# A change to a kernel

A Trainium2 kernel in Tile for eight cores. Each change is traced through the code before it is run; then its result is given, and at the end why.

## The inputs

From the reference program:

~~~python
D_MODEL = 1024
BATCH = 1
SEQ = 512
DEPTH = 1
CHUNK = 64
D_MIX = D_MODEL
HEAD_DIM = 64
ATT_HEADS = (D_MIX // 2) // HEAD_DIM
ATT_KV_HEADS = 2
ATT_GROUP = ATT_HEADS // ATT_KV_HEADS
D_ATT = ATT_HEADS * HEAD_DIM
D_KV = ATT_KV_HEADS * HEAD_DIM
WINDOW = 128
WINDOW_CHUNKS = WINDOW // CHUNK
ROPE_THETA = 10000.0
D_LRU = D_MIX - D_ATT
LRU_BLOCKS = 8
LRU_BLOCK_DIM = D_LRU // LRU_BLOCKS
CONV_WIDTH = 4
LRU_C = 8.0
D_IN_PROJ = D_ATT + 2 * D_KV + 2 * D_LRU
MEM_TOKENS = 256
MEM_HEADS = 4
MEM_HEAD_DIM = D_MODEL // MEM_HEADS
N_GROUPS = 4
EXPERTS_PER_GROUP = 4
N_EXPERTS = N_GROUPS * EXPERTS_PER_GROUP
TOP_K = 2
D_EXPERT = D_MODEL // 2
DEEPNORM_ALPHA = (2.0 * DEPTH) ** 0.25
DEEPNORM_BETA = (8.0 * DEPTH) ** -0.25
LN_EPS = 1e-5
NEG_INF = -1e30
kernel_name = "hybrid_swa_sink_rglru_hmoe_deepnorm"
~~~

The reference program's inputs, by name, type and shape, before any split over the cores:

~~~text
x: bfloat16 [1, 512, 1024]
mem: bfloat16 [1, 256, 1024]
ln_in_g: bfloat16 [1024]
ln_in_b: bfloat16 [1024]
w_in: bfloat16 [1, 1024, 1792]
attn_sink: bfloat16 [1, 8]
conv_w: bfloat16 [1, 4, 512]
conv_b: bfloat16 [1, 512]
w_rgate: bfloat16 [1, 8, 64, 64]
b_rgate: bfloat16 [1, 512]
w_igate: bfloat16 [1, 8, 64, 64]
b_igate: bfloat16 [1, 512]
lru_lambda: bfloat16 [1, 512]
norm_attn_g: bfloat16 [1, 512]
norm_lru_g: bfloat16 [1, 512]
w_out: bfloat16 [1, 1024, 1024]
ln1_g: bfloat16 [1, 1024]
ln1_b: bfloat16 [1, 1024]
wq_mem: bfloat16 [1, 1024, 1024]
wk_mem: bfloat16 [1, 1024, 1024]
wv_mem: bfloat16 [1, 1024, 1024]
wo_mem: bfloat16 [1, 1024, 1024]
ln2_g: bfloat16 [1, 1024]
ln2_b: bfloat16 [1, 1024]
w_router_group: bfloat16 [1, 1024, 4]
b_router_group: bfloat16 [1, 4]
w_router_expert: bfloat16 [1, 4, 1024, 4]
b_router_expert: bfloat16 [1, 4, 4]
w_gate_e: bfloat16 [1, 16, 1024, 512]
w_up_e: bfloat16 [1, 16, 1024, 512]
w_down_e: bfloat16 [1, 16, 512, 1024]
ln3_g: bfloat16 [1, 1024]
ln3_b: bfloat16 [1, 1024]
~~~

## The kernel

This version passes the check below. Parts that the changes do not touch are left out, as marked.

~~~python
import numpy as np
from concourse import mybir
import concourse.bass as bass
F32 = mybir.dt.float32
BF = mybir.dt.bfloat16
I32 = mybir.dt.int32
FH = mybir.dt.float16
AF = mybir.ActivationFunctionType
ALU = mybir.AluOpType
AX = mybir.AxisListType
ALPHA = 2.0 ** 0.25
EPS = 1e-5
C8 = ("core_a", "core_b", "hbm")
RG = [list(range(8))]
def input_shard_spec():
    return {
        "conv_w": (None, None, C8),
        "conv_b": (None, C8),
        "w_rgate": (None, C8, None, None),
        "b_rgate": (None, C8),
        "w_igate": (None, C8, None, None),
        "b_igate": (None, C8),
# ... lines 23 to 26 left out
    }
def _consts():
    ident = np.eye(128, dtype=np.float32)
    msk = np.zeros((128, 2), np.float32)
# ... lines 31 to 38 left out
    ut[:64] = np.triu(np.ones((64, 64)), 1)
    io = np.broadcast_to(np.arange(1, 65, dtype=np.float32), (128, 64))
    b = np.ascontiguousarray(np.concatenate([cos, sin, ut, io], axis=1))
    return a, b
def kernel(tc, ins, outs):
    nc = tc.nc
    V, S, G, T, SP = nc.vector, nc.scalar, nc.gpsimd, nc.tensor, nc.sync
# ... lines 46 to 48 left out
    cstb_d = nc.inline_tensor(cbn, "cstb_tab")
    def tt(eng, o, a, b, op):
        eng.tensor_tensor(out=o, in0=a, in1=b, op=op)
    with tc.sbuf_pool(name="sb", bufs=1) as sb:
        cur = [sb]
        def til(shape, dt, name):
            return cur[0].tile(shape, dt, name=name)
        def ptil(shape, dt, name):
            return sb.tile(shape, dt, name=name)
        stage1 = tc.sbuf_pool(name="sb1", bufs=1)
        pid = SP.partition_id()
        cur[0] = stage1.__enter__()
# ... lines 61 to 63 left out
        wsrc = ins["w_in"][0].rearrange("(k p) n -> p k n", p=128)
        csta = ptil([128, 130], F32, "csta")
        cstb = ptil([128, 384], F32, "cstb")
        veca = til([16, 128], BF, "veca")
        S.dma_start(out=csta[:], in_=csta_d[:, :])
        S.dma_start(out=veca[0:8, :], in_=ins["ln_in_g"].rearrange("(k p) -> k p", p=128))
        S.dma_start(out=veca[8:16, :], in_=ins["ln_in_b"].rearrange("(k p) -> k p", p=128))
# ... lines 71 to 82 left out
        rbias = ptil([64, 20], BF, "rbias")
        S.dma_start(out=vecl[0:4, :].rearrange("a (h n) -> a h n", h=2), in_=ins["conv_w"][0].unsqueeze(1).broadcast_to([4, 2, 64]))
        for i, n in enumerate(["conv_b", "b_rgate", "b_igate", "lru_lambda"]):
            S.dma_start(out=vecl[4 + i:5 + i, :].rearrange("a (h n) -> a h n", h=2), in_=ins[n][:, :].unsqueeze(1).broadcast_to([1, 2, 64]))
        S.dma_start(out=sinkb[:], in_=ins["attn_sink"][:, :].broadcast_to([128, 1]))
        for h in range(2):
            G.dma_start(out=wri[64 * h:64 * h + 64, 0, :], in_=ins["w_rgate"][0, 0])
            G.dma_start(out=wri[64 * h:64 * h + 64, 1, :], in_=ins["w_igate"][0, 0])
        G.dma_start(out=vecs[48:56, 0:64], in_=ins["norm_attn_g"][0].rearrange("(k p) -> k p", p=64))
        G.dma_start(out=vecs[48:56, 64:128], in_=ins["norm_lru_g"][0].rearrange("(k p) -> k p", p=64))
        for i, n in enumerate(["ln1_g", "ln1_b", "ln2_g", "ln2_b", "ln3_g", "ln3_b"]):
            G.dma_start(out=vecs[8 * i:8 * i + 8, :], in_=ins[n][0].rearrange("(k p) -> k p", p=128))
        G.dma_start(out=wr[:, :, 0:4], in_=ins["w_router_group"][0].rearrange("(k p) n -> p k n", p=128))
        for g in range(4):
            G.dma_start(out=wr[:, :, 4 + 4 * g:8 + 4 * g], in_=ins["w_router_expert"][0, g].rearrange("(k p) n -> p k n", p=128))
        G.dma_start(out=rbias[:, 0:4], in_=ins["b_router_group"][:, :].broadcast_to([64, 4]))
        G.dma_start(out=rbias[:, 4:20], in_=ins["b_router_expert"][0:1].rearrange("o g e -> o (g e)").broadcast_to([64, 16]))
        xo = til([64, 1024], BF, "xo")
        SP.dma_start(out=cstb[:], in_=cstb_d[:, :])
# ... lines 102 to 110 left out
        SP.dma_start(out=wout[64:128], in_=ins["w_out"][0, 512:1024].rearrange("(k p) n -> p k n", p=64))
        wq = ptil([128, 8, 1024], BF, "wq")
        wo = ptil([128, 8, 1024], BF, "wo")
        wge = ptil([128, 2, 8, 512], BF, "wge")
        wue = ptil([128, 2, 8, 512], BF, "wue")
        wde = ptil([128, 2, 4, 1024], BF, "wde")
        idf = csta[:, 0:128]
        cos = cstb[:, 0:128].rearrange("p (j f) -> p j f", j=4)
        sin = cstb[:, 128:256].rearrange("p (j f) -> p j f", j=4)
        idb = ptil([128, 128], BF, "idb")
        V.tensor_copy(out=idb[:], in_=idf)
        idh = ptil([128, 128], FH, "idh")
        onesb = ptil([128, 128], BF, "onesb")
        onesd = ptil([128, 128], BF, "onesd")
        utri = ptil([64, 64], FH, "utri")
        iot = ptil([64, 64], F32, "iot")
        ones64 = ptil([64, 128], FH, "ones64")
        epst = ptil([128, 1], F32, "epst")
        hf5 = ptil([128, 8], F32, "hf5")
        xl = til([128, 260], F32, "xl")
        ve = til([128, 4, 64], F32, "ve")
        V.memset(epst[:], EPS)
        V.memset(onesb[:], 1.0 / 1024)
        V.memset(onesd[:], 0.0)
        V.memset(onesd[0:64, 0:64], 1.0 / 512)
        V.memset(onesd[64:128, 64:128], 1.0 / 512)
        V.memset(ones64[:], 1.0)
        V.memset(hf5[:, 0:4], 0.5)
        V.memset(hf5[:, 4:8], -0.5)
        V.memset(xl[0:64, 0:4], 0.0)
        V.memset(ve[64:128, 0, :], 0.0)
        vT = ptil([128, 80], F32, "vT")
        ng6 = til([128, 8, 2, 3], BF, "ng6")
        whi = til([128, 8, 320], BF, "whi")
        wlo = til([128, 8, 320], BF, "wlo")
        hi6 = til([6, 320], BF, "hi6")
        cb6 = til([6, 320], BF, "cb6")
        xT = til([128, 8, 512], BF, "xT")
        ms = til([128, 4, 2], F32, "ms")
        t3 = til([128, 4, 3], F32, "t3")
        ms9 = til([128, 4, 3, 3], BF, "ms9")
        rstd = t3[:, :, 2]
        msT = til([6, 512], BF, "msT")
        rstdb = til([128, 512], F32, "rstdb")
        qkv = til([128, 4, 192], F32, "qkv")
        qk = til([128, 4, 2, 64], F32, "qk")
        yT = ptil([128, 512], F32, "yT")
        spc = til([128, 8], F32, "spc")
        kv = ptil([128, 512], FH, "kv")
        kvall = ptil([128, 8, 512], FH, "kvall")
        x0a = ptil([128, 8, 64], F32, "x0a")
        yr = ptil([128, 8, 64], F32, "yr")
        with tc.psum_pool(name="ps1", bufs=1) as ps:
            def pst(shape, dt, name, tag=None, bufs=1):
                return ps.tile(shape, dt, name=name, tag=tag or name, bufs=bufs)
            def xtr(j):
                tp = pst([128, 8, 128], BF, "tp", tag="tp", bufs=2)
                for k in range(8):
                    T.transpose(tp[:, k, :], xs[:, j, 128 * k:128 * k + 128], idb[:])
                V.tensor_copy(out=xT[:, 0:4, 128 * j:128 * j + 128], in_=tp[:, 0:4, :])
                S.copy(xT[:, 4:8, 128 * j:128 * j + 128], tp[:, 4:8, :])
            bst = til([128, 4, 2, 6], F32, "bst")
            def stats(j):
                for h in range(2):
                    V.bn_stats(out=bst[:, j, h, :], in_=xs[:, j, 512 * h:512 * h + 512])
                V.bn_aggr(out=ms[:, j, :], in_=bst[:, j, :, :].rearrange("p a b -> p (a b)"))
            xtr(0)
            vps = pst([128, 16], BF, "vps", tag="small", bufs=2)
            T.transpose(vps[:], veca[:], idb[0:16, 0:16])
            V.tensor_copy(out=vT[:, 0:16], in_=vps[:])
            V.tensor_copy(out=ng6[:], in_=vT[:, 0:16].rearrange("p (t k) -> p k t", t=2).unsqueeze(3).broadcast_to([128, 8, 2, 3]))
            v3p = pst([128, 8], BF, "v3p", tag="small", bufs=2)
            T.transpose(v3p[:], vecl[:], idb[0:8, 0:8])
            V.tensor_copy(out=vT[:, 72:80], in_=v3p[:])
            cw = lambda i: vT[:, 72 + i:73 + i]
            S.activation(spc[:, 0:1], cw(7), AF.Exp, scale=-1.0)
            S.activation(spc[:, 1:2], spc[:, 0:1], AF.Ln, bias=1.0)
            V.tensor_scalar(out=spc[:, 2:3], in0=spc[:, 1:2], scalar1=-4.0, scalar2=None, op0=ALU.mult)
            V.tensor_scalar(out=spc[:, 3:5], in0=vT[:, 77:79], scalar1=0.5, scalar2=None, op0=ALU.mult)
            S.activation(spc[:, 5:6], spc[:, 2:3], AF.Exp)
            stats(0)
            xtr(1)
            stats(1)
            xtr(2)
            xtr(3)
            def wsc(k, a, b, eng):
                if eng is S:
                    S.activation(whi[:, k, a:b], w[:, k, a:b], AF.Copy, scale=vT[:, k:k + 1])
                else:
                    eng.tensor_scalar(out=whi[:, k, a:b], in0=w[:, k, a:b], scalar1=vT[:, k:k + 1], scalar2=None, op0=ALU.mult)
                V.scalar_tensor_tensor(out=wlo[:, k, a:b], in0=w[:, k, a:b], scalar=vT[:, k:k + 1], in1=whi[:, k, a:b], op0=ALU.mult, op1=ALU.subtract)
            gx = pst([128, 512], F32, "gx")
            for k in range(8):
                wsc(k, 192, 320, V)
                T.matmul(gx[:], whi[:, k, 192:320], xT[:, k, :], start=(k == 0), stop=False)
                T.matmul(gx[:], wlo[:, k, 192:320], xT[:, k, :], start=False, stop=False)
            stats(2)
            stats(3)
            for k in range(8):
                wsc(k, 0, 192, S)
            V.tensor_scalar(out=t3[:, :, 0], in0=ms[:, :, 0], scalar1=-1.0, scalar2=None, op0=ALU.mult)
            V.tensor_scalar(out=ms[:, :, 1], in0=ms[:, :, 1], scalar1=EPS, scalar2=None, op0=ALU.add)
            tt(G, t3[:, :, 1], ms[:, :, 1], hf5[:, 0:4], ALU.pow)
            V.reciprocal(out=t3[:, :, 2], in_=t3[:, :, 1])
            V.tensor_copy(out=ms9[:, :, :, 0:2], in_=t3[:].unsqueeze(3).broadcast_to([128, 4, 3, 2]))
            tt(V, ms9[:, :, :, 2], t3[:], ms9[:, :, :, 0], ALU.subtract)
            cps = pst([6, 320], F32, "cps", tag="small", bufs=2)
            for k in range(8):
                T.matmul(cps[:], ng6[:, k].rearrange("p a b -> p (a b)"), w[:, k, :], start=(k == 0), stop=(k == 7))
            S.copy(hi6[:], cps[:])
            V.scalar_tensor_tensor(out=cb6[:], in0=hi6[:], scalar=csta[0:6, 128:129], in1=cps[:], op0=ALU.mult, op1=ALU.add)
            mps = pst([6, 512], F32, "mps", tag="small", bufs=2)
            for j in range(4):
                T.matmul(mps[:, 128 * j:128 * j + 128], ms9[:, j, 0:2, :].rearrange("p a b -> p (a b)"), idb[:], start=True, stop=True)
            S.copy(msT[:], mps[:])
            rps = pst([128, 512], F32, "rps", tag="small", bufs=2)
            for j in range(4):
                T.matmul(rps[:, 128 * j:128 * j + 128], ms9[:, j, 2, 0:1].broadcast_to([128, 128]), idb[:], start=True, stop=False)
                T.matmul(rps[:, 128 * j:128 * j + 128], ms9[:, j, 2, 2:3].broadcast_to([128, 128]), idb[:], start=False, stop=True)
            T.matmul(gx[:], cb6[:, 192:320], msT[:], start=False, stop=True)
            S.copy(rstdb[:], rps[:])
            qp = [pst([128, 2, 192], F32, "qp%d" % j) for j in range(2)]
            def qproj(j):
                o = qp[j // 2][:, j % 2, :]
                for k in range(8):
                    T.matmul(o, xT[:, k, 128 * j:128 * j + 128], whi[:, k, 0:192], start=(k == 0), stop=False)
                    T.matmul(o, xT[:, k, 128 * j:128 * j + 128], wlo[:, k, 0:192], start=False, stop=False)
                T.matmul(o, msT[:, 128 * j:128 * j + 128], cb6[:, 0:192], start=False, stop=True)
                S.activation(qkv[:, j, :], o, AF.Copy, scale=rstd[:, j:j + 1])
            qproj(0)
            qproj(1)
            H = 256
            gs = til([128, H], F32, "gs")
            tt(V, xl[0:64, 4:260], gx[0:64, 0:256], rstdb[0:64, 0:256], ALU.mult)
            tt(V, xl[64:128, 1:260], gx[0:64, 253:512], rstdb[0:64, 253:512], ALU.mult)
            xc = til([128, H], F32, "xc")
            V.tensor_scalar(out=xc[:], in0=xl[:, 1:257], scalar1=cw(0), scalar2=cw(4), op0=ALU.mult, op1=ALU.add)
            for i in range(1, 4):
                V.scalar_tensor_tensor(out=xc[:], in0=xl[:, 1 + i:257 + i], scalar=cw(i), in1=xc[:], op0=ALU.mult, op1=ALU.add)
            xch = til([128, H], FH, "xch")
            xcl = til([128, H], FH, "xcl")
            S.copy(xch[:], xc[:])
            tt(V, xcl[:], xc[:], xch[:], ALU.subtract)
            tt(V, gs[0:64, :], gx[64:128, 0:256], rstdb[64:128, 0:256], ALU.mult)
            tt(V, gs[64:128, :], gx[64:128, 256:512], rstdb[64:128, 256:512], ALU.mult)
            qproj(2)
            rp = pst([128, H], F32, "rp", tag="small", bufs=2)
            ip = pst([128, H], F32, "ip", tag="small", bufs=2)
            for g, dst in enumerate((rp, ip)):
                for h in range(2):
                    q = slice(64 * h, 64 * h + 64)
                    T.matmul(dst[q, :], wri[q, g, :], xch[q, :], start=True, stop=False)
                    T.matmul(dst[q, :], wri[q, g, :], xcl[q, :], start=False, stop=True)
            av = til([128, H], F32, "av")
            S.activation(av[:], rp[:], AF.Tanh, scale=0.5, bias=spc[:, 3:4])
            ti = til([128, H], F32, "ti")
            S.activation(ti[:], ip[:], AF.Tanh, scale=0.5, bias=spc[:, 4:5])
            g2 = til([128, H], F32, "g2")
            S.activation(g2[:], gs[:], AF.Square)
            S.activation(av[:], av[:], AF.Exp, scale=spc[:, 2:3], bias=spc[:, 2:3])
            V.tensor_scalar(out=g2[:], in0=g2[:], scalar1=0.044715, scalar2=1.0, op0=ALU.mult, op1=ALU.add)
            V.scalar_tensor_tensor(out=ti[:], in0=ti[:], scalar=1.0, in1=xc[:], op0=ALU.add, op1=ALU.mult)
            om = til([128, H], F32, "om")
            V.scalar_tensor_tensor(out=om[:], in0=av[:], scalar=-1.0, in1=av[:], op0=ALU.mult, op1=ALU.mult)
            V.tensor_scalar(out=om[:], in0=om[:], scalar1=1.0, scalar2=0.0, op0=ALU.add, op1=ALU.max)
            tt(V, g2[:], g2[:], gs[:], ALU.mult)
            S.activation(g2[:], g2[:], AF.Tanh, scale=0.7978845608028654)
            S.activation(om[:], om[:], AF.Sqrt, scale=0.25)
            S.activation(spc[:, 6:7], om[:, 0:1], AF.Exp)
            qproj(3)
            q4 = qkv[:, :, 0:128].rearrange("p j (h c f) -> p j h c f", h=2, c=2)
            qk5 = qk[:].rearrange("p j h (c f) -> p j h c f", c=2)
            ra = til([128, 4, 2, 32], F32, "ra")
            rb = til([128, 4, 2, 32], F32, "rb")
            qT = til([64, 512], F32, "qT")
            kT = til([64, 512], F32, "kT")
            nsink = til([128, 2], F32, "nsink")
            V.tensor_scalar(out=nsink[:, 0:1], in0=sinkb[:], scalar1=-1.0, scalar2=None, op0=ALU.mult)
            V.tensor_copy(out=nsink[:, 1:2], in_=sinkb[:])
            PT = til([128, 4, 128], F32, "PT")
            def rope(hf):
                js = slice(2 * hf, 2 * hf + 2)
                t1, t2 = q4[:, js, :, 0, :], q4[:, js, :, 1, :]
                o1, o2 = qk5[:, js, :, 0, :], qk5[:, js, :, 1, :]
                cb4 = cos[:, js].unsqueeze(2).broadcast_to([128, 2, 2, 32])
                sb4 = sin[:, js].unsqueeze(2).broadcast_to([128, 2, 2, 32])
                tt(G, rb[:, js], t1, sb4, ALU.mult)
                tt(G, o2, t2, cb4, ALU.mult)
                tt(G, o2, o2, rb[:, js], ALU.add)
                tt(V, ra[:, js], t2, sb4, ALU.mult)
                tt(V, o1, t1, cb4, ALU.mult)
                tt(V, o1, o1, ra[:, js], ALU.subtract)
                G.tensor_copy(out=ve[0:64, js, :], in_=qkv[0:64, js, 128:192])
                if hf:
                    G.tensor_copy(out=ve[64:128, 2:4, :], in_=qkv[64:128, 1:3, 128:192])
                else:
                    G.tensor_copy(out=ve[64:128, 1, :], in_=qkv[64:128, 0, 128:192])
            def heads(hf):
                cs = slice(256 * hf, 256 * hf + 256)
                tr = pst([64, 2, 256], F32, "tr", tag="tr")
                for j in range(2):
                    for i in range(2):
                        T.transpose(tr[:, i, 128 * j:128 * j + 128], qk[:, 2 * hf + j, i, :], idf)
                S.copy(qT[:, cs], tr[:, 0, :])
                V.tensor_copy(out=kT[:, cs], in_=tr[:, 1, :])
            def scores(hf):
                sp = pst([128, 2, 128], F32, "sp", tag="qp%d" % hf)
                if hf == 0:
                    V.memset(sp[0:64, 0, 64:128], -1e30)
                for c in range(4 * hf, 4 * hf + 4):
                    j = c // 2 - 2 * hf
                    qc = qT[:, 64 * c:64 * c + 64]
                    if c % 2:
                        T.matmul(sp[64:128, j, :], qc, kT[:, 64 * c - 64:64 * c + 64], start=True, stop=True)
                    else:
                        T.matmul(sp[0:64, j, 0:64], qc, kT[:, 64 * c:64 * c + 64], start=True, stop=True)
                        if c:
                            T.matmul(sp[0:64, j, 64:128], qc, kT[:, 64 * c - 64:64 * c], start=True, stop=True)
                nm = til([128, 2], F32, "nm%d" % hf)
                V.reduce_max(out=nm[:], in_=sp[:], axis=AX.X)
                V.tensor_scalar(out=nm[:], in0=nm[:], scalar1=-0.125, scalar2=nsink[:, 0:1], op0=ALU.mult, op1=ALU.min)
                pp = til([128, 2, 128], F32, "pp%d" % hf)
                den = til([128, 2], F32, "den%d" % hf)
                es = til([128, 2], F32, "es%d" % hf)
                for j in range(2):
                    S.activation(pp[:, j, :], sp[:, j, :], AF.Exp, scale=0.125, bias=nm[:, j:j + 1], accum_out=den[:, j:j + 1])
                S.activation(es[:], nm[:], AF.Exp, bias=nsink[:, 1:2])
                return pp, den, es
            def probs(hf, st):
                pp, den, es = st
                tt(V, den[:], den[:], es[:], ALU.add)
                V.reciprocal(out=den[:], in_=den[:])
                for j in range(2):
                    V.tensor_scalar(out=pp[:, j, :], in0=pp[:, j, :], scalar1=den[:, j:j + 1], scalar2=None, op0=ALU.mult)
            def pv(hf, st):
                pp = st[0]
                ptp = pst([128, 2, 128], F32, "ptp", tag="tr")
                for j in range(2):
                    T.transpose(ptp[:, j, :], pp[:, j, :], idf)
                S.copy(PT[:, 2 * hf:2 * hf + 2, :], ptp[:])
                yp = pst([64, 256], F32, "yp", tag="qp%d" % hf)
                for c in range(4 * hf, 4 * hf + 4):
                    j = c // 2
                    vv = qkv[:, j, 128:192] if c % 2 else ve[:, j, :]
                    T.matmul(yp[:, 64 * c - 256 * hf:64 * c + 64 - 256 * hf], vv, PT[:, j, 64 * (c % 2):64 * (c % 2) + 64], start=True, stop=True)
                S.copy(yT[0:64, 256 * hf:256 * hf + 256], yp[:])
            memT = til([128, 8, 256], BF, "memT")
            def mtr(k2):
                tp = pst([128, 4, 256], BF, "tpm", tag="tp", bufs=2)
                for kk in range(4):
                    for j in range(2):
                        T.transpose(tp[:, kk, 128 * j:128 * j + 128], mem[:, j, 128 * (4 * k2 + kk):128 * (4 * k2 + kk) + 128], idb[:])
                S.copy(memT[:, 4 * k2:4 * k2 + 4, :], tp[:])
            mtr(0)
            mtr(1)
            rope(0)
            heads(0)
            kvp = pst([128, 512], F32, "kvp", tag="gx")
            for k in range(8):
                T.matmul(kvp[:, 0:256], wk[:, k, :], memT[:, k, :], start=(k == 0), stop=(k == 7))
            for j in range(2):
                for k in range(8):
                    T.matmul(kvp[:, 256 + 128 * j:384 + 128 * j], memT[:, k, 128 * j:128 * j + 128], wv[:, k, :], start=(k == 0), stop=(k == 7))
            S.copy(kv[:], kvp[:])
            with tc.collective(replica_groups=RG, shared_outs=[kvall[:]], sems=1) as cc:
                (rs,) = cc.sems
                inc = cc.remote_dma_broadcast_einops(kvall[:], kv[:], remote_sem=rs, repeat="R p f -> S p R f")
                cc.wait_inc(rs, inc, acquire=[kvall[:]])
            hh = til([128, H], F32, "hh")
            hi = til([128, 1], F32, "hinit")
            V.scalar_tensor_tensor(out=ti[:], in0=ti[:], scalar=1.0, in1=om[:], op0=ALU.mult, op1=ALU.mult)
            V.tensor_tensor_scan(out=hh[0:64, :], data0=av[0:64, :], data1=ti[0:64, :], initial=0.0, op0=ALU.mult, op1=ALU.add)
            V.tensor_copy(out=hi[64:128, :], in_=hh[0:64, 255:256])
            rope(1)
            st0 = scores(0)
            V.tensor_tensor_scan(out=hh[64:128, :], data0=av[64:128, :], data1=ti[64:128, :], initial=hi[64:128, 0:1], op0=ALU.mult, op1=ALU.add)
            heads(1)
            probs(0, st0)
            st1 = scores(1)
            pv(0, st0)
            V.scalar_tensor_tensor(out=g2[:], in0=g2[:], scalar=1.0, in1=gs[:], op0=ALU.add, op1=ALU.mult)
            probs(1, st1)
            pv(1, st1)
            for h in range(2):
                V.scalar_tensor_tensor(out=yT[64:128, 256 * h:256 * h + 256], in0=g2[64 * h:64 * h + 64, :], scalar=0.5, in1=hh[64 * h:64 * h + 64, :], op0=ALU.mult, op1=ALU.mult)
            with tc.collective(replica_groups=RG, shared_outs=[yr[:]], sems=1) as cc:
                (rs,) = cc.sems
                inc = cc.remote_dma_broadcast_einops(yr[:], yT[:].rearrange("p (s f) -> p s f", s=8), remote_sem=rs, rearrange="R p S f -> S p R f")
                cc.wait_inc(rs, inc, acquire=[yr[:]])
            v2p = pst([128, 56], BF, "v2p", tag="tp", bufs=2)
            T.transpose(v2p[:], vecs[:], idb[0:56, 0:56])
            V.tensor_copy(out=vT[:, 16:72], in_=v2p[:])
            bso = til([64, 2, 6], F32, "bso")
            mvo = til([64, 2], F32, "mvo")
            for h in range(2):
                V.bn_stats(out=bso[:, h, :], in_=xo[:, 512 * h:512 * h + 512])
            V.bn_aggr(out=mvo[:], in_=bso[:].rearrange("p a b -> p (a b)"))
            V.tensor_scalar(out=mvo[:, 1:2], in0=mvo[:, 1:2], scalar1=EPS, scalar2=None, op0=ALU.add)
            tt(G, mvo[:, 1:2], mvo[:, 1:2], hf5[0:64, 4:5], ALU.pow)
            xh = til([64, 1024], F32, "xh")
            V.tensor_scalar(out=xh[:], in0=xo[:], scalar1=mvo[:, 0:1], scalar2=mvo[:, 1:2], op0=ALU.subtract, op1=ALU.mult)
            xop = pst([128, 8, 64], F32, "xop", tag="small", bufs=2)
            for k in range(8):
                T.transpose(xop[:, k, :], xh[:, 128 * k:128 * k + 128], csta[0:64, 0:64])
            ga = til([128, 16], F32, "ga")
            V.tensor_scalar(out=ga[:], in0=vT[:, 0:16], scalar1=ALPHA, scalar2=None, op0=ALU.mult)
            tt(V, x0a[:], xop[:], ga[:, 0:8].unsqueeze(2).broadcast_to([128, 8, 64]), ALU.mult)
            tt(V, x0a[:], x0a[:], ga[:, 8:16].unsqueeze(2).broadcast_to([128, 8, 64]), ALU.add)
            V.tensor_copy(out=idh[:], in_=idf)
            V.tensor_copy(out=utri[:], in_=cstb[0:64, 256:320])
            V.tensor_copy(out=iot[:], in_=cstb[0:64, 320:384])
            V.tensor_copy(out=wq[0:1, 0, 0:1], in_=yr[0:1, 0, 0:1])
            SP.dma_start(out=wq[:], in_=ins["wq_mem"][0].rearrange("(k p) n -> p k n", p=128))
            SP.dma_start(out=wo[:], in_=ins["wo_mem"][0].rearrange("(k p) n -> p k n", p=128))
            for e in range(2):
                SP.dma_start(out=wge[:, e], in_=ins["w_gate_e"][0, bass.ds(pid + 8 * e, 1)].rearrange("o (k p) n -> p (o k) n", p=128))
                SP.dma_start(out=wue[:, e], in_=ins["w_up_e"][0, bass.ds(pid + 8 * e, 1)].rearrange("o (k p) n -> p (o k) n", p=128))
                SP.dma_start(out=wde[:, e], in_=ins["w_down_e"][0, bass.ds(pid + 8 * e, 1)].rearrange("o (k p) n -> p (o k) n", p=128))
        stage1.__exit__(None, None, None)
        stage2 = tc.sbuf_pool(name="sb2", bufs=1, reuse_waits="tile")
        cur[0] = stage2.__enter__()
        xdA = til([128, 8, 8, 32], BF, "xdA")
        xdB = til([128, 8, 3, 8, 32], BF, "xdB")
        xgA = til([128, 8, 8, 32], BF, "xgA")
# ... lines 435 to 443 left out
        G.memset(ysB[:], 0.0)
        def b64(ap2):
            return ap2.unsqueeze(2).broadcast_to([128, 8, 64])
        def bm(ap2):
            return ap2.unsqueeze(1).broadcast_to([128, 8, 64])
        with tc.psum_pool(name="ps2", bufs=1) as ps:
            def pst(shape, dt, name, tag=None, bufs=1):
                return ps.tile(shape, dt, name=name, tag=tag or name, bufs=bufs)
            def layer_norm(z, gcol, name):
                zz = til([128, 8, 2, 64], BF, "lnzz")
                S.copy(zz[:, :, 0, :], z[:])
                S.activation(zz[:, :, 1, :], z[:], AF.Square)
                sp_ = pst([128, 2, 64], F32, name + "st", tag="st")
                for k in range(8):
                    T.matmul(sp_[:].rearrange("p a b -> p (a b)"), onesb[:], zz[:, k].rearrange("p a b -> p (a b)"), start=(k == 0), stop=(k == 7))
                st = til([128, 4, 64], F32, "lnsts")
                V.tensor_copy(out=st[:, 0:2, :], in_=sp_[:])
                V.scalar_tensor_tensor(out=st[:, 2, :], in0=st[:, 0, :], scalar=-1.0, in1=st[:, 0, :], op0=ALU.mult, op1=ALU.mult)
                V.scalar_tensor_tensor(out=st[:, 2, :], in0=st[:, 1, :], scalar=EPS, in1=st[:, 2, :], op0=ALU.add, op1=ALU.add)
                S.activation(st[:, 2, :], st[:, 2, :], AF.Sqrt)
                V.reciprocal(out=st[:, 3, :], in_=st[:, 2, :])
                u = til([128, 8, 64], F32, name + "u")
                tt(V, u[:], z[:], bm(st[:, 0, :]), ALU.subtract)
                tt(V, u[:], u[:], bm(st[:, 3, :]), ALU.mult)
                tt(V, u[:], u[:], b64(vT[:, gcol:gcol + 8]), ALU.mult)
                tt(V, u[:], u[:], b64(vT[:, gcol + 8:gcol + 16]), ALU.add)
                return u
            sq = til([128, 8, 64], BF, "sq")
            S.activation(sq[:], yr[:], AF.Square)
            rmp = pst([128, 64], F32, "rmp", tag="st")
            for k in range(8):
                T.matmul(rmp[:], onesd[:], sq[:, k, :], start=(k == 0), stop=(k == 7))
            rm = til([128, 64], F32, "rm")
            S.activation(rm[:], rmp[:], AF.Sqrt, bias=epst[:, 0:1])
            V.reciprocal(out=rm[:], in_=rm[:])
            yg = til([128, 8, 64], F32, "yg")
            tt(G, yg[:], yr[:], b64(vT[:, 64:72]), ALU.mult)
            tt(V, yg[:], yg[:], bm(rm[:]), ALU.mult)
            yh = til([128, 8, 2, 64], BF, "yh")
            S.copy(yh[:, :, 0, :], yg[:])
            tt(V, yh[:, :, 1, :], yg[:], yh[:, :, 0, :], ALU.subtract)
            mp = pst([128, 8, 64], F32, "mp", tag="mp", bufs=2)
            for m in range(8):
                for k in range(8):
                    for hl in range(2):
                        T.matmul(mp[:, m, :], wout[:, k, 128 * m:128 * m + 128], yh[:, k, hl, :], start=(k == 0 and hl == 0), stop=(k == 7 and hl == 1))
            z1 = til([128, 8, 64], F32, "z1")
            tt(V, z1[:], mp[:], x0a[:], ALU.add)
            x1 = layer_norm(z1, 16, "n1")
            x1h = til([128, 8, 64], FH, "x1h")
            S.copy(x1h[:], x1[:])
            q2p = pst([128, 8, 64], F32, "q2p", tag="mp", bufs=2)
            for m in range(8):
                for k in range(8):
                    T.matmul(q2p[:, m, :], wq[:, k, 128 * m:128 * m + 128], x1h[:, k, :], start=(k == 0), stop=(k == 7))
            q2 = til([128, 8, 64], FH, "q2")
            S.copy(q2[:], q2p[:])
            s2p = pst([128, 2, 256], F32, "s2p", tag="U", bufs=2)
            for hp in range(2):
                for h in range(2):
# ... lines 504 to 511 left out
            for hp in range(2):
                S.activation(p2[:, hp, :], s2p[:, hp, :], AF.Exp, scale=0.0625, bias=mx2[:, hp:hp + 1], accum_out=d2[:, hp:hp + 1])
            V.reciprocal(out=d2[:], in_=d2[:])
            p2h = til([128, 2, 256], FH, "p2h")
            for hp in range(2):
# ... lines 517 to 522 left out
            V.tensor_copy(out=PT2[:], in_=p2t[:])
            o2p = pst([128, 8, 64], F32, "o2p", tag="mp", bufs=2)
            for m in range(8):
                hd = m // 2
                for mt in range(2):
                    T.matmul(o2p[:, m, :], kvall[:, m, 256 + 128 * mt:384 + 128 * mt], PT2[:, hd // 2, mt, 64 * (hd % 2):64 * (hd % 2) + 64], start=(mt == 0), stop=(mt == 1))
            o2h = til([128, 8, 64], FH, "o2h")
            S.copy(o2h[:], o2p[:])
            ymp = pst([128, 8, 64], F32, "ymp", tag="mp", bufs=2)
            for m in range(8):
                for k in range(8):
                    T.matmul(ymp[:, m, :], wo[:, k, 128 * m:128 * m + 128], o2h[:, k, :], start=(k == 0), stop=(k == 7))
            z2 = til([128, 8, 64], F32, "z2")
            V.scalar_tensor_tensor(out=z2[:], in0=x1[:], scalar=ALPHA, in1=ymp[:], op0=ALU.mult, op1=ALU.add)
# ... lines 537 to 602 left out
            ET = mybir.EngineType
# ... lines 604 to 609 left out
            def onehot(j):
                P = til([64, 8, 2, 16], BF, "P%d" % j)
                tt(V, P[:], q1b.unsqueeze(3).broadcast_to([64, 8, 2, 16]), iot[:, 16 * j:16 * j + 16].unsqueeze(1).unsqueeze(1).broadcast_to([64, 8, 2, 16]), ALU.is_equal)
                ohs[j] = P
            def dispatch(j):
                for mm in range(4):
                    dp = pst([128, 2, 256], F32, "dp", tag=("G" if mm % 2 else "U"), bufs=2)
                    for m2 in range(2):
                        m = 2 * mm + m2
                        T.matmul(dp[:, m2, :], x2t[:, 128 * m:128 * m + 128], ohs[j][:].rearrange("p s l c -> p (s l c)"), start=True, stop=True)
                    o = xd[j][:, :, 2 * mm:2 * mm + 2, :].rearrange("p s m f -> p m s f")
                    i = dp[:].rearrange("p m (s f) -> p m s f", s=8)
                    if mm % 2:
                        S.copy(o, i)
                    else:
                        V.tensor_copy(out=o, in_=i)
            def ship(dst, src, pat):
                with tc.collective(replica_groups=RG, shared_outs=[dst], sems=1) as cc:
                    (rs,) = cc.sems
                    inc = cc.remote_dma_broadcast_einops(dst, src, remote_sem=rs, rearrange=pat)
                    cc.wait_inc(rs, inc, acquire=[dst])
            def ffn(j, el):
                Gp = pst([128, 4, 128], F32, "Gp", tag="G", bufs=2)
                Up = pst([128, 4, 128], F32, "Up", tag="U", bufs=2)
# ... lines 634 to 643 left out
                for h in range(2):
# ... lines 645 to 649 left out
                    else:
                        V.tensor_copy(out=ys[j][:, el, 512 * h:512 * h + 512], in_=Yp[:])
            def gate_slots(j):
                gpj = til([64, 2, 8, 16], BF, "gpj")
                tt(V, gpj[:], ohs[j][:].rearrange("p s l c -> p l s c"), gates[:].rearrange("p a b -> p (a b)").rearrange("p (l s) -> p l s", l=2).unsqueeze(3).broadcast_to([64, 2, 8, 16]), ALU.mult)
                gtp = pst([128, 2, 64], BF, "gtp", tag="st")
                for el in range(2):
                    T.transpose(gtp[:, el, :], gpj[:, el].rearrange("p s c -> p (s c)"), idb[0:64, 0:64])
                V.tensor_copy(out=Sg[j][:], in_=gtp[:])
            FWD = "R p S f -> S p R f"
            BCK = "R (S c) f -> S (R c) f"
# ... lines 661 to 680 left out
            ybA = cur[0].tile([128, 3, 2, 1024], BF, name="ybA", tag="xdB")
            ybB = cur[0].tile([128, 2, 1024], BF, name="ybB", tag="xdA")
# ... lines 683 to 705 left out
            oall = sb.tile([64, 8, 1024], BF, name="oall", tag="wq")
# ... lines 707 to 713 left out
~~~

## The check

Each version is built for the chip and then run in the instruction-level simulator with its race detector on. The run must end, and the outputs must be finite and agree with the reference within bounds. A version can fail by a data race, a semaphore race, a deadlock, NaN or inf, wrong values, a read of memory that it has not written, or a refusal by the build. The simulator fills memory that was never written with NaN and refuses most reads of bytes that still belong to an earlier tile. Tile gives a tile its slot at its first write; tiles of one tag take their slots in the order in which the code first writes them, while other ready work may be reordered; a deadlock over slots is found when the kernel is built.

## Change 1, to the kernel above

~~~diff
--- before.py
+++ after.py
@@ -129,6 +129,8 @@
         hf5 = ptil([128, 8], F32, "hf5")
         xl = til([128, 260], F32, "xl")
         ve = til([128, 4, 64], F32, "ve")
+        zw = til([128, 512], BF, "zw")
+        V.memset(zw[:], 0.0)
         V.memset(epst[:], EPS)
         V.memset(onesb[:], 1.0 / 1024)
         V.memset(onesd[:], 0.0)
@@ -174,12 +176,68 @@
                 for h in range(2):
                     V.bn_stats(out=bst[:, j, h, :], in_=xs[:, j, 512 * h:512 * h + 512])
                 V.bn_aggr(out=ms[:, j, :], in_=bst[:, j, :, :].rearrange("p a b -> p (a b)"))
+            def wsc(k, a, b):
+                V.tensor_scalar(out=whi[:, k, a:b], in0=w[:, k, a:b], scalar1=vT[:, k:k + 1], scalar2=None, op0=ALU.mult)
+                V.scalar_tensor_tensor(out=wlo[:, k, a:b], in0=w[:, k, a:b], scalar=vT[:, k:k + 1], in1=whi[:, k, a:b], op0=ALU.mult, op1=ALU.subtract)
+            S.activation(spc[:, 7:8], epst[:], AF.Sqrt)
             xtr(0)
             vps = pst([128, 16], BF, "vps", tag="small", bufs=2)
             T.transpose(vps[:], veca[:], idb[0:16, 0:16])
-            V.tensor_copy(out=vT[:, 0:16], in_=vps[:])
+            S.copy(vT[:, 0:16], vps[:])
+            stats(0)
+            xtr(1)
+            stats(1)
+            xtr(2)
+            xtr(3)
             V.tensor_copy(out=ng6[:], in_=vT[:, 0:16].rearrange("p (t k) -> p k t", t=2).unsqueeze(3).broadcast_to([128, 8, 2, 3]))
-            v3p = pst([128, 8], BF, "v3p", tag="small", bufs=2)
+            wps = pst([128, 512], F32, "wps", tag="qp2")
+            for i in range(9):
+                T.matmul(wps[:], onesb[:], zw[:], start=True, stop=True)
+            stats(2)
+            gx = pst([128, 512], F32, "gx")
+            for k in range(4):
+                wsc(k, 192, 320)
+                T.matmul(gx[:], whi[:, k, 192:320], xT[:, k, :], start=(k == 0), stop=False)
+                T.matmul(gx[:], wlo[:, k, 192:320], xT[:, k, :], start=False, stop=False)
+            stats(3)
+            V.tensor_scalar(out=t3[:, :, 0], in0=ms[:, :, 0], scalar1=-1.0, scalar2=None, op0=ALU.mult)
+            S.activation(t3[:, :, 1], ms[:, :, 1], AF.Sqrt, bias=epst[:, 0:1])
+            for k in range(4, 8):
+                wsc(k, 192, 320)
+                T.matmul(gx[:], whi[:, k, 192:320], xT[:, k, :], start=False, stop=False)
+                T.matmul(gx[:], wlo[:, k, 192:320], xT[:, k, :], start=False, stop=False)
+            V.reciprocal(out=t3[:, :, 2], in_=t3[:, :, 1])
+            V.tensor_copy(out=ms9[:, :, :, 0:2], in_=t3[:].unsqueeze(3).broadcast_to([128, 4, 3, 2]))
+            tt(V, ms9[:, :, :, 2], t3[:], ms9[:, :, :, 0], ALU.subtract)
+            cps = pst([6, 320], F32, "cps", tag="small", bufs=2)
+            for k in range(8):
+                T.matmul(cps[:], ng6[:, k].rearrange("p a b -> p (a b)"), w[:, k, :], start=(k == 0), stop=(k == 7))
+            S.copy(hi6[:], cps[:])
+            mps = pst([6, 512], F32, "mps", tag="small", bufs=2)
+            for j in range(4):
+                T.matmul(mps[:, 128 * j:128 * j + 128], ms9[:, j, 0:2, :].rearrange("p a b -> p (a b)"), idb[:], start=True, stop=True)
+            S.copy(msT[:], mps[:])
+            for k in range(4):
+                wsc(k, 0, 192)
+            V.scalar_tensor_tensor(out=cb6[:], in0=hi6[:], scalar=csta[0:6, 128:129], in1=cps[:], op0=ALU.mult, op1=ALU.add)
+            for k in range(4, 8):
+                wsc(k, 0, 192)
+            rps = pst([128, 512], F32, "rps", tag="small", bufs=2)
+            for j in range(4):
+                T.matmul(rps[:, 128 * j:128 * j + 128], ms9[:, j, 2, 0:1].broadcast_to([128, 128]), idb[:], start=True, stop=False)
+                T.matmul(rps[:, 128 * j:128 * j + 128], ms9[:, j, 2, 2:3].broadcast_to([128, 128]), idb[:], start=False, stop=True)
+            S.copy(rstdb[:], rps[:])
+            def qproj(j, tag):
+                o = pst([128, 192], F32, "qpj", tag=tag)
+                for k in range(8):
+                    T.matmul(o[:], xT[:, k, 128 * j:128 * j + 128], whi[:, k, 0:192], start=(k == 0), stop=False)
+                    T.matmul(o[:], xT[:, k, 128 * j:128 * j + 128], wlo[:, k, 0:192], start=False, stop=False)
+                T.matmul(o[:], msT[:, 128 * j:128 * j + 128], cb6[:, 0:192], start=False, stop=True)
+                S.activation(qkv[:, j, :], o[:], AF.Copy, scale=rstd[:, j:j + 1])
+            T.matmul(gx[:], cb6[:, 192:320], msT[:], start=False, stop=True)
+            qproj(0, "qp0")
+            qproj(1, "qp1")
+            v3p = pst([128, 8], BF, "v3p", tag="tp", bufs=2)
             T.transpose(v3p[:], vecl[:], idb[0:8, 0:8])
             V.tensor_copy(out=vT[:, 72:80], in_=v3p[:])
             cw = lambda i: vT[:, 72 + i:73 + i]
@@ -188,57 +246,6 @@
             V.tensor_scalar(out=spc[:, 2:3], in0=spc[:, 1:2], scalar1=-4.0, scalar2=None, op0=ALU.mult)
             V.tensor_scalar(out=spc[:, 3:5], in0=vT[:, 77:79], scalar1=0.5, scalar2=None, op0=ALU.mult)
             S.activation(spc[:, 5:6], spc[:, 2:3], AF.Exp)
-            stats(0)
-            xtr(1)
-            stats(1)
-            xtr(2)
-            xtr(3)
-            def wsc(k, a, b, eng):
-                if eng is S:
-                    S.activation(whi[:, k, a:b], w[:, k, a:b], AF.Copy, scale=vT[:, k:k + 1])
-                else:
-                    eng.tensor_scalar(out=whi[:, k, a:b], in0=w[:, k, a:b], scalar1=vT[:, k:k + 1], scalar2=None, op0=ALU.mult)
-                V.scalar_tensor_tensor(out=wlo[:, k, a:b], in0=w[:, k, a:b], scalar=vT[:, k:k + 1], in1=whi[:, k, a:b], op0=ALU.mult, op1=ALU.subtract)
-            gx = pst([128, 512], F32, "gx")
-            for k in range(8):
-                wsc(k, 192, 320, V)
-                T.matmul(gx[:], whi[:, k, 192:320], xT[:, k, :], start=(k == 0), stop=False)
-                T.matmul(gx[:], wlo[:, k, 192:320], xT[:, k, :], start=False, stop=False)
-            stats(2)
-            stats(3)
-            for k in range(8):
-                wsc(k, 0, 192, S)
-            V.tensor_scalar(out=t3[:, :, 0], in0=ms[:, :, 0], scalar1=-1.0, scalar2=None, op0=ALU.mult)
-            V.tensor_scalar(out=ms[:, :, 1], in0=ms[:, :, 1], scalar1=EPS, scalar2=None, op0=ALU.add)
-            tt(G, t3[:, :, 1], ms[:, :, 1], hf5[:, 0:4], ALU.pow)
-            V.reciprocal(out=t3[:, :, 2], in_=t3[:, :, 1])
-            V.tensor_copy(out=ms9[:, :, :, 0:2], in_=t3[:].unsqueeze(3).broadcast_to([128, 4, 3, 2]))
-            tt(V, ms9[:, :, :, 2], t3[:], ms9[:, :, :, 0], ALU.subtract)
-            cps = pst([6, 320], F32, "cps", tag="small", bufs=2)
-            for k in range(8):
-                T.matmul(cps[:], ng6[:, k].rearrange("p a b -> p (a b)"), w[:, k, :], start=(k == 0), stop=(k == 7))
-            S.copy(hi6[:], cps[:])
-            V.scalar_tensor_tensor(out=cb6[:], in0=hi6[:], scalar=csta[0:6, 128:129], in1=cps[:], op0=ALU.mult, op1=ALU.add)
-            mps = pst([6, 512], F32, "mps", tag="small", bufs=2)
-            for j in range(4):
-                T.matmul(mps[:, 128 * j:128 * j + 128], ms9[:, j, 0:2, :].rearrange("p a b -> p (a b)"), idb[:], start=True, stop=True)
-            S.copy(msT[:], mps[:])
-            rps = pst([128, 512], F32, "rps", tag="small", bufs=2)
-            for j in range(4):
-                T.matmul(rps[:, 128 * j:128 * j + 128], ms9[:, j, 2, 0:1].broadcast_to([128, 128]), idb[:], start=True, stop=False)
-                T.matmul(rps[:, 128 * j:128 * j + 128], ms9[:, j, 2, 2:3].broadcast_to([128, 128]), idb[:], start=False, stop=True)
-            T.matmul(gx[:], cb6[:, 192:320], msT[:], start=False, stop=True)
-            S.copy(rstdb[:], rps[:])
-            qp = [pst([128, 2, 192], F32, "qp%d" % j) for j in range(2)]
-            def qproj(j):
-                o = qp[j // 2][:, j % 2, :]
-                for k in range(8):
-                    T.matmul(o, xT[:, k, 128 * j:128 * j + 128], whi[:, k, 0:192], start=(k == 0), stop=False)
-                    T.matmul(o, xT[:, k, 128 * j:128 * j + 128], wlo[:, k, 0:192], start=False, stop=False)
-                T.matmul(o, msT[:, 128 * j:128 * j + 128], cb6[:, 0:192], start=False, stop=True)
-                S.activation(qkv[:, j, :], o, AF.Copy, scale=rstd[:, j:j + 1])
-            qproj(0)
-            qproj(1)
             H = 256
             gs = til([128, H], F32, "gs")
             tt(V, xl[0:64, 4:260], gx[0:64, 0:256], rstdb[0:64, 0:256], ALU.mult)
@@ -253,7 +260,7 @@
             tt(V, xcl[:], xc[:], xch[:], ALU.subtract)
             tt(V, gs[0:64, :], gx[64:128, 0:256], rstdb[64:128, 0:256], ALU.mult)
             tt(V, gs[64:128, :], gx[64:128, 256:512], rstdb[64:128, 256:512], ALU.mult)
-            qproj(2)
+            qproj(2, "qp2")
             rp = pst([128, H], F32, "rp", tag="small", bufs=2)
             ip = pst([128, H], F32, "ip", tag="small", bufs=2)
             for g, dst in enumerate((rp, ip)):
@@ -277,7 +284,7 @@
             S.activation(g2[:], g2[:], AF.Tanh, scale=0.7978845608028654)
             S.activation(om[:], om[:], AF.Sqrt, scale=0.25)
             S.activation(spc[:, 6:7], om[:, 0:1], AF.Exp)
-            qproj(3)
+            qproj(3, "qp0")
             q4 = qkv[:, :, 0:128].rearrange("p j (h c f) -> p j h c f", h=2, c=2)
             qk5 = qk[:].rearrange("p j h (c f) -> p j h c f", c=2)
             ra = til([128, 4, 2, 32], F32, "ra")
@@ -307,14 +314,14 @@
                     G.tensor_copy(out=ve[64:128, 1, :], in_=qkv[64:128, 0, 128:192])
             def heads(hf):
                 cs = slice(256 * hf, 256 * hf + 256)
-                tr = pst([64, 2, 256], F32, "tr", tag="tr")
+                tr = pst([64, 2, 256], F32, "tr", tag="qp%d" % (1 + hf))
                 for j in range(2):
                     for i in range(2):
                         T.transpose(tr[:, i, 128 * j:128 * j + 128], qk[:, 2 * hf + j, i, :], idf)
                 S.copy(qT[:, cs], tr[:, 0, :])
                 V.tensor_copy(out=kT[:, cs], in_=tr[:, 1, :])
             def scores(hf):
-                sp = pst([128, 2, 128], F32, "sp", tag="qp%d" % hf)
+                sp = pst([128, 2, 128], F32, "sp", tag="qp0" if hf else "sp0")
                 if hf == 0:
                     V.memset(sp[0:64, 0, 64:128], -1e30)
                 for c in range(4 * hf, 4 * hf + 4):
@@ -344,11 +351,11 @@
                     V.tensor_scalar(out=pp[:, j, :], in0=pp[:, j, :], scalar1=den[:, j:j + 1], scalar2=None, op0=ALU.mult)
             def pv(hf, st):
                 pp = st[0]
-                ptp = pst([128, 2, 128], F32, "ptp", tag="tr")
+                ptp = pst([128, 2, 128], F32, "ptp", tag="qp%d" % (1 + hf))
                 for j in range(2):
                     T.transpose(ptp[:, j, :], pp[:, j, :], idf)
                 S.copy(PT[:, 2 * hf:2 * hf + 2, :], ptp[:])
-                yp = pst([64, 256], F32, "yp", tag="qp%d" % hf)
+                yp = pst([64, 256], F32, "yp", tag="qp0" if hf else "sp0")
                 for c in range(4 * hf, 4 * hf + 4):
                     j = c // 2
                     vv = qkv[:, j, 128:192] if c % 2 else ve[:, j, :]
@@ -365,7 +372,7 @@
             mtr(1)
             rope(0)
             heads(0)
-            kvp = pst([128, 512], F32, "kvp", tag="gx")
+            kvp = pst([128, 512], F32, "kvp", tag="tp", bufs=2)
             for k in range(8):
                 T.matmul(kvp[:, 0:256], wk[:, k, :], memT[:, k, :], start=(k == 0), stop=(k == 7))
             for j in range(2):
@@ -419,7 +426,8 @@
             V.tensor_copy(out=idh[:], in_=idf)
             V.tensor_copy(out=utri[:], in_=cstb[0:64, 256:320])
             V.tensor_copy(out=iot[:], in_=cstb[0:64, 320:384])
-            V.tensor_copy(out=wq[0:1, 0, 0:1], in_=yr[0:1, 0, 0:1])
+            for t_ in (wq[0:1, 0, 0:1], wo[0:1, 0, 0:1], wge[0:1, 0, 0, 0:1], wge[0:1, 1, 0, 0:1], wue[0:1, 0, 0, 0:1], wue[0:1, 1, 0, 0:1], wde[0:1, 0, 0, 0:1], wde[0:1, 1, 0, 0:1]):
+                G.tensor_copy(out=t_, in_=yr[0:1, 0, 0:1])
             SP.dma_start(out=wq[:], in_=ins["wq_mem"][0].rearrange("(k p) n -> p k n", p=128))
             SP.dma_start(out=wo[:], in_=ins["wo_mem"][0].rearrange("(k p) n -> p k n", p=128))
             for e in range(2):
~~~

### Trace

1. The diff in its order.
 - `zw`, [128,512] BF (1024 bytes per partition), memset to 0.
 - Prologue reordered: `wsc` becomes V only, a `Sqrt` into `spc[:, 7:8]` is added, `vT[:, 0:16]` is written by S, and nine matmuls go into `wps` (tag `qp2`).
 - `gx` runs in two loops of four; rstd comes from a ScalarE `Sqrt` with bias `epst` instead of a `pow` on G.
 - `cps`, `mps`, `rps` stay in tag `small`; `v3p` moves from `small` to `tp`.
 - `qproj` takes a tag and makes `qpj` [128,192] F32 in `qp0`, `qp1`, `qp2`, `qp0`.
 - `tr` and `ptp` move from tag `tr` to `qp1` (hf 0) and `qp2` (hf 1).
 - `sp` and `yp` go to `sp0` (hf 0) and `qp0` (hf 1).
 - `kvp` moves from `gx` to `tp`.
 - The one-element copy that holds back the `wq` load becomes eight copies on G.

2. `zw` and the warm-up matmuls. `V.memset(zw[:], 0.0)` and `V.memset(onesb[:], 1.0 / 1024)` both precede `T.matmul(wps[:], onesb[:], zw[:], start=True, stop=True)`. The output is 512 F32, 2048 bytes, one bank. Nothing reads `wps`, so the next user of `qp2` only has to follow its last matmul. The operands are written under those names before the read.

3. The new ScalarE instructions. `S.activation(spc[:, 7:8], epst[:], AF.Sqrt)` follows the memset of `epst`; column 7 has no other printed user. `S.copy(vT[:, 0:16], vps[:])` reads BF from PSUM, which the Trainium skill's PSUM page permits, and writes SBUF. The later `ng6` copy and `wsc` read `vT[:, 0:16]` after it in program order, so Tile makes those dependencies.

4. Does rstd keep its meaning? Before: `ms[:, :, 1] + EPS`, power 0.5 on G, then reciprocal. After: `S.activation(t3[:, :, 1], ms[:, :, 1], AF.Sqrt, bias=epst[:, 0:1])`, then the same reciprocal into `t3[:, :, 2]`. That is sqrt(var + 1e-5) both times. `stats(3)` precedes the read, so all four `ms` columns are written. `ms9` and `rstd = t3[:, :, 2]` are unchanged in meaning. The ScalarE approximation error measured for sqrt over [1,2) is 58 ULP at most, far below a plausible bound.

5. The `gx` group. First loop k = 0..3: k = 0 has `start=True`, the rest False. Second loop k = 4, middle 5, last 7: all `start=False, stop=False`. The closing matmul with `cb6` and `msT` has `stop=True`. `whi[:, k, 192:320]` and `wlo` are written by `wsc(k, 192, 320)` just before each pair. The two loops `wsc(0..3, 0, 192)` and `wsc(4..7, 0, 192)` fill the remaining columns before `qproj(0)`. `cb6` is written between them, `msT` before them. No coefficient is lost.

6. Slot order in `small` (two slots): `vps`, `cps`, `mps`, `rps`, `rp`, `ip`, then `xop`. `mps` takes `vps`'s slot after the S copy. `rps` needs `cps` or `mps` released; the readers of `cps` are `hi6` and `cb6`, the reader of `mps` is the copy into `msT`, and all of these instructions are written before `rps`. No cycle.

7. Slot order in the others. `tp`: four `tp` tiles, `v3p`, `tpm` twice, `kvp`, `v2p`; each has its reader before the second following tile. `qp2`: `wps`, `qpj` of 2, `tr` of heads(1), `ptp` of pv(1). `qp1`: `qpj` of 1, `tr` of heads(0), `ptp` of pv(0). `qp0`: `qpj` of 0, `qpj` of 3, `sp` of scores(1), `yp` of pv(1). `sp0`: `sp` of scores(0), `yp` of pv(0). In pv(0), `yp` needs `sp` read, and its readers, the reduce_max and two Exp activations, are inside scores(0). No deadlock over slots appears.

8. Do the tags still fit PSUM? There are 8 banks of 2 KiB per partition, and a PSUM slot is padded to one bank. Before the change the tags in `ps1` were `tp` 2, `small` 2, `gx` 1, `qp0` 1, `qp1` 1, `tr` 1: 8 banks, exactly full. Every tile creation in this pool is in printed lines.

9. The same count after the change. `tp` has bufs=2: 2 banks. `small` has bufs=2: 4 in all. `wps` opens `qp2`: 5. `gx`: 6. `qproj(0, "qp0")`: 7. `qproj(1, "qp1")`: 8. Tag `tr` is gone, since both users now say `tag="qp%d" % (1 + hf)`. Then `tag="qp0" if hf else "sp0"` opens `sp0`: 9. Nine banks are 18432 bytes against 16384.

10. Could `sp0` share with something? Its tiles are 1024 bytes each: `sp` is 2 x 128 x 4, `yp` is 256 x 4. `qp0`'s largest tile is also 1024 bytes, so raw bytes would be 4096 + 4096 + 2048 (`gx`) + 2048 (`qp1`) + 2048 (`qp2`) + 1024 + 1024 = 16384. That only helps if two slots may lie in one bank, and padding to a bank excludes it. Could lifetimes rescue it, as `gx` is dead by scores(0)? Without `offset=`, slots are shared only among tiles of the same tag. `gx` now has just one tile, because `kvp` moved out, yet its bank remains the slot of tag `gx`; nothing hands it to `sp0` while the pool is open. The pool closes only after the `SP.dma_start` loads. The suspicion stands.

11. The eight G copies. Each target lies in a `wq`, `wo`, `wge`, `wue` or `wde` region which a later `SP.dma_start` overwrites whole: e = 0 and e = 1 elements are covered by the loop. The source is `yr`, acquired by the collective. SBUF to SBUF F32 to BF is ordinary for G, and no PSUM is touched. The write-after-write on each region orders the load after the copy.

12. SBUF grows only by `zw`, 1024 bytes, and the total cannot be formed from printed lines. PSUM decides: nine one-bank slots against eight banks, independent of schedule and met at allocation, before anything runs. The reordered data flow, groups and slot orders otherwise hold. The forecast is a build refusal for lack of PSUM space. The residual doubt is whether the builder could put the two 1024-byte slots in one bank, which the stated padding speaks against.

Verdict before the run: the build refuses it (chance of passing: 5 in 100).

### Result

The version was refused by the build.

~~~text
ValueError: Not enough space for pool "ps1" with 18 kb per partition, max_allocated=0 in MemoryType.PSUM. There was 8 banks left
Pool allocated at kernel.py:183
~~~

## Trying a fix

Step 9 found it: nine one-bank slots are the message's 18 kb for pool "ps1", against its 8 banks left. `sp0` is the ninth. The repair must remove one tag; `gx`, dead before `scores(0)` and vacated by `kvp`, can take both `sp0` tiles.

~~~diff
--- before.py
+++ after.py
@@ -322,5 +322,5 @@
                 V.tensor_copy(out=kT[:, cs], in_=tr[:, 1, :])
             def scores(hf):
-                sp = pst([128, 2, 128], F32, "sp", tag="qp0" if hf else "sp0")
+                sp = pst([128, 2, 128], F32, "sp", tag="qp0" if hf else "gx")
                 if hf == 0:
                     V.memset(sp[0:64, 0, 64:128], -1e30)
@@ -356,5 +356,5 @@
                     T.transpose(ptp[:, j, :], pp[:, j, :], idf)
                 S.copy(PT[:, 2 * hf:2 * hf + 2, :], ptp[:])
-                yp = pst([64, 256], F32, "yp", tag="qp0" if hf else "sp0")
+                yp = pst([64, 256], F32, "yp", tag="qp0" if hf else "gx")
                 for c in range(4 * hf, 4 * hf + 4):
                     j = c // 2
~~~

The pool comes to eight banks, 16 kb. Tag `gx` then holds `gx`, `sp` of `scores(0)` and `yp` of `pv(0)` in that order; the last readers of `gx` fill `xl` and `gs`, long before `scores(0)`, so no slot cycle is expected. The remaining risk is what the refusal hid: `zw` adds 1024 bytes to an SBUF total that the printed lines do not give, and the reordered prologue has not yet run. Both weigh little. Chance of passing: 87 in 100.

The patched version passed the check.

The run confirms that the pool now fits, that `zw` fits in SBUF and that the reordered prologue passes; the patched version was not run on a chip. The patch cures the fault and gives up a bank of half 0's own: its `sp` now waits for the readers of `gx`. The two hunks were run only together. "must remove one tag" is too strong: the count needs one slot fewer, which a smaller `bufs` also gives.

## Why change 1 failed

Each distinct tag of a pool keeps `bufs` slots while the pool is open, each at least one bank in PSUM, and without `offset=` slots are shared only within a tag. The padding and tag rules are Tile's; the bank count is on the Trainium skill's PSUM page. Before the change, half 0's `sp` and `yp` reused `qp0`, and `kvp` reused `gx`, so no tag came on top of the full eight.

On a chip. The build refuses this version, so no program exists and nothing reaches a chip.

The trace in hindsight. Step 9 decided it, with step 10 excluding shared banks. The slot orders of steps 6 and 7 hold, and the patched version keeps them except that `sp` and `yp` of half 0 follow the `gx` tile in its slot.

The refusal settles step 12's residual doubt about two 1024-byte slots in one bank. Step 12 left the SBUF total unformed; the patched version keeps `zw` and passes, so that growth fits. Step 4's accuracy guess is likewise covered by that pass in the simulator.

To carry over. When a change renames PSUM tags, and no tile is placed with `offset=`, recount the pool's slots as the sum of `bufs` over all distinct tags, one bank at least per slot, against the banks that other open PSUM pools leave of the 8; a tag that loses its other tiles still keeps its bank.
